# A change to a kernel

A Trainium2 kernel in raw Bass. Each change is traced through the code before it is run; then its result is given, and at the end why.

## The inputs

From the reference program:

~~~python
D_MODEL = 1024
BATCH = 1
SEQ = 512
DEPTH = 1
DEC_BATCH = 8
DEC_SEQ = 4
PAST_LEN = 2048
PAGE_SIZE = 128
N_HEADS = 8
N_KV_HEADS = 2
HEAD_DIM = 64
GQA_GROUP = N_HEADS // N_KV_HEADS
D_ATTN = N_HEADS * HEAD_DIM
D_CONV = D_MODEL - D_ATTN
D_MIX = D_ATTN + D_CONV
D_KV = N_KV_HEADS * HEAD_DIM
D_IN = D_ATTN + 2 * D_KV + 3 * D_CONV
CONV_WIDTH = 3
WINDOW = 128
BLOCK = 128
N_META = 16
N_BUCKETS = 32
MAX_DISTANCE = 128
D_FF = 2816
DN_ALPHA = (2 * DEPTH) ** 0.25
DN_BETA = (8 * DEPTH) ** -0.25
LN_EPS = 1e-5
kernel_name = "hymba_swa_shortconv_macaron_deepnorm_step"
_drawn_inputs = setup_inputs
def setup_inputs(seed: int = 0) -> dict:
    key = jax.random.key(seed)
    ks = jax.random.split(key, 16)
    nrm = lambda k, shape: jax.random.normal(k, shape, jnp.float32)
    x_prompt = nrm(ks[0], (BATCH, SEQ, D_MODEL))
    x_sample = nrm(ks[1], (DEC_BATCH, DEC_SEQ, D_MODEL))
    cache_k = nrm(ks[2], (DEPTH, DEC_BATCH, WINDOW, N_KV_HEADS, HEAD_DIM))
    cache_v = nrm(ks[3], (DEPTH, DEC_BATCH, WINDOW, N_KV_HEADS, HEAD_DIM)) * DN_BETA
    state_conv = nrm(ks[4], (DEPTH, DEC_BATCH, CONV_WIDTH - 1, D_CONV)) * DN_BETA
    meta_tokens = nrm(ks[5], (N_META, D_MODEL))
    rel_bias = 0.5 * nrm(ks[6], (N_BUCKETS, N_HEADS))
    col_scale = jnp.concatenate([
        jnp.ones((D_ATTN + D_KV,), jnp.float32),
        jnp.full((D_KV,), DN_BETA, jnp.float32),
        jnp.ones((2 * D_CONV,), jnp.float32),
        jnp.full((D_CONV,), DN_BETA, jnp.float32)])
    w_in = nrm(ks[7], (DEPTH, D_MODEL, D_IN)) * (D_MODEL ** -0.5) * col_scale
    conv_w = nrm(ks[8], (DEPTH, CONV_WIDTH, D_CONV)) * (CONV_WIDTH ** -0.5)
    attn_sink = nrm(ks[9], (DEPTH, N_HEADS))
    w_out = nrm(ks[10], (DEPTH, D_MIX, D_MODEL)) * (D_MIX ** -0.5) * DN_BETA
    ffn_w_gate = nrm(ks[11], (DEPTH, 2, D_MODEL, D_FF)) * (D_MODEL ** -0.5)
    ffn_w_up = nrm(ks[12], (DEPTH, 2, D_MODEL, D_FF)) * (D_MODEL ** -0.5) * DN_BETA
    ffn_w_down = nrm(ks[13], (DEPTH, 2, D_FF, D_MODEL)) * (D_FF ** -0.5) * DN_BETA
    ln_g = 1.0 + 0.02 * nrm(ks[14], (DEPTH, 3, D_MODEL))
    ln_b = 0.02 * nrm(ks[15], (DEPTH, 3, D_MODEL))
    return {"x_prompt": x_prompt, "x_sample": x_sample, "cache_k": cache_k,
            "cache_v": cache_v, "state_conv": state_conv, "meta_tokens": meta_tokens,
            "rel_bias": rel_bias, "w_in": w_in, "conv_w": conv_w, "attn_sink": attn_sink,
            "w_out": w_out, "ffn_w_gate": ffn_w_gate, "ffn_w_up": ffn_w_up,
            "ffn_w_down": ffn_w_down, "ln_g": ln_g, "ln_b": ln_b}
def setup_inputs(seed=0):
    import zlib
    import numpy as np
    out = dict(_drawn_inputs(seed))
    spreads = {}
    factors = {'meta_tokens': 3.589, 'rel_bias': 3.87, 'attn_sink': 8.0}
    for name, (base, spread) in spreads.items():
        noise = np.random.default_rng([zlib.crc32(name.encode()), seed]).standard_normal(out[name].shape)
        drawn = base * np.exp(spread * noise) if base else spread * noise
        out[name] = __import__('jax').numpy.asarray(drawn.astype(out[name].dtype))
    for name, factor in factors.items():
        out[name] = (out[name] * factor).astype(out[name].dtype)
    return out
~~~

## The kernel

This version passes the check below. Parts that the changes do not touch are left out, as marked.

~~~python
from contextlib import ExitStack
import numpy as np
import concourse.bass as bass
from concourse import mybir
from concourse.alu_op_type import AluOpType as ALU
ACT = mybir.ActivationFunctionType
F32 = mybir.dt.float32
F32R = mybir.dt.float32r
AX_X = mybir.AxisListType.X
P = 128
D_MODEL = 1024
SEQ = 512
N_META = 16
DEC_BATCH = 8
# ... lines 15 to 17 left out
GQA = N_HEADS // N_KV
# ... lines 19 to 22 left out
WINDOW = 128
# ... lines 24 to 30 left out
PROMPT = N_META + SEQ
SAMPLE = DEC_BATCH * DEC_SEQ
TOK = PROMPT + SAMPLE
HALF = TOK // 2
KT = D_MODEL // P
FT = D_FF // P
CT = D_CONV // P
XT = 112
N_XT = TOK // XT
LAST_KEYS = PROMPT - WINDOW
QT = KT // 2
SLOTS = 4
RING = 6
RAWS = 8
N_PAIRS = FT // 2 - 1
# ... lines 46 to 68 left out
UNITS = plan_units()
U_GU = (UNITS.index(("gu", 0, 0)), UNITS.index(("gu", 1, 0)))
# ... lines 71 to 90 left out
        for half in range(2):
# ... lines 92 to 149 left out
def plan_slots():
    ring, last, slot, before = list(range(RING)), {}, [], []
# ... lines 152 to 160 left out
        last[at] = n
# ... lines 162 to 168 left out
def plan_loads():
# ... lines 170 to 176 left out
    last, total, at, before, arrived = {}, [0] * RAWS, {}, {}, {}
# ... lines 178 to 185 left out
        before[n, b] = last.get(r)
        last[r] = (n, b)
# ... lines 188 to 191 left out
LOADS, RAW, LOAD_BEFORE, ARRIVED = plan_loads()
# ... lines 193 to 212 left out
def r_count(L, c):
    return r_at("wo", L - 2 + c // KT, c % KT) if L in (2, 3) else r_at(L // 4, 1, c, L % 2)
# ... lines 215 to 230 left out
def build(nc, x_prompt, x_sample, cache_k, cache_v, state_conv, meta_tokens, rel_bias, w_in, conv_w,
# ... lines 232 to 235 left out
    with ctx:
# ... lines 237 to 240 left out
        x_res = sb("x_res", [P, KT, TOK])
# ... lines 242 to 244 left out
        w_sum = sb("w_sum", [P, SLOTS, KT * P], F32, sums)
# ... lines 246 to 248 left out
        mean_of = sb("mean_of", [P, P])
# ... lines 250 to 253 left out
        ln_sum = sb("ln_sum", [P, 2, HALF])
# ... lines 255 to 329 left out
        banks = ctx.enter_context(nc.psum_tensor("banks", [P, 8, 512], F32))
        acc = [banks[:, i, :] for i in range(4)]
        aux = [banks[:, 4 + i, :] for i in range(4)]
        bias_dram = nc.dram_tensor("bias_dram", (N_HEADS, QMAX, T_W), F32, kind="Internal").ap()
        weights_in = [sem(f"weights_in{i}") for i in range(RAWS)]
# ... lines 335 to 341 left out
        outputs_out = sem("outputs_out")
# ... lines 343 to 357 left out
        blocks_summed = sem("blocks_summed")
# ... lines 359 to 374 left out
        res_biased = sem("res_biased")
# ... lines 376 to 379 left out
        r_done = sem("r_done")
        sum_done = sem("sum_done")
        mean_done = sem("mean_done")
        centered = sem("centered")
# ... lines 384 to 427 left out
        att_done = sem("att_done")
        att_hi = sem("att_hi")
        att_lo = sem("att_lo")
        def cols(half, late=0):
# ... lines 432 to 437 stand in the diff
            return width(L % 2, L >= 2)
        G0, B0, C0 = 0, 24, 48
        def raw(key, k):
            r = RAW[key]
# ... lines 442 to 454 left out
        h0_sb, h1_sb, c22_sb = (silu_g, h_f32), ln_sum, ln_sq
# ... lines 456 to 478 left out
        MIXER_OUTS = 2 + 2 + 2 * DEC_BATCH + 3
# ... lines 480 to 504 left out
        def copy_v_tiles(act, part):
            act.wait_ge(vt_done, part + 1)
            for i, (slot, src, t0, w) in enumerate(V_TILES[part]):
                last = nc.scalar.activation(v_tok[0:w, slot, :], aux[2 + i // 4][0:w, (i % 4) * P:(i % 4 + 1) * P], ACT.Copy)
            last.then_inc(vt_copied, 1)
# ... lines 510 to 521 left out
        def _(sp):
# ... lines 523 to 533 left out
            def pair(f, j):
                for b in ("11", "12", "21", "22"):
                    key = (pair_unit(f, j), b)
                    w = (w_gate if b[0] == "1" else w_up)[0, f].rearrange("(k p) n -> p k n", p=P)
                    k0, n0 = (0 if b[1] == "1" else QT), (2 + 2 * j) * P
# ... lines 539 to 558 left out
            def load_tokens(part):
                for t in X_PARTS[part]:
                    first, end = max(t * XT - N_META, 0), min((t + 1) * XT - N_META, SEQ)
# ... lines 562 to 595 left out
            for n, (kind, c) in enumerate(WI_ORDER):
# ... lines 597 to 599 left out
                if kind == "q":
                    for g in range(N_KV):
                        at = (GQA * g + c) * HEAD_DIM
                        sp.dma_start(raw((n, ""), KT)[:, :, g * HEAD_DIM:(g + 1) * HEAD_DIM],
                                     w_in_k[:, :, at:at + HEAD_DIM]).then_inc(weights_in[r], 16)
                else:
                    at = COL0[kind] + c * P
                    sp.dma_start(raw((n, ""), KT), w_in_k[:, :, at:at + P]).then_inc(weights_in[r], 16)
                if n == U_WI + 7:
# ... lines 609 to 630 left out
                    for new, old in ((new_k_sample, cache_k), (new_v_sample, cache_v)):
                        sp.dma_start(new[0][:, 0:WINDOW - DEC_SEQ], old[0][:, DEC_SEQ:WINDOW]).then_inc(outputs_out, 16)
            for n in range(U_WO, U_GU[1]):
# ... lines 634 to 636 left out
                for g in range(N_KV):
                    src = w_out[0][g * GQA * HEAD_DIM:(g + 1) * GQA * HEAD_DIM, c * P:(c + 1) * P]
                    sp.dma_start(raw((n, ""), KT)[g * HEAD_DIM:(g + 1) * HEAD_DIM, 0:GQA, :],
                                 src.rearrange("(k p) n -> p k n", p=HEAD_DIM)).then_inc(weights_in[r], 16)
                sp.dma_start(raw((n, ""), KT)[:, GQA:KT, :],
                             w_out[0][D_ATTN:, c * P:(c + 1) * P].rearrange("(k p) n -> p k n", p=P)
                             ).then_inc(weights_in[r], 16)
# ... lines 644 to 646 left out
            sp.dma_start(new_k_prompt[0, 0].rearrange("s g e -> s (g e)"), v_tok[:, 10, kv]).then_inc(outputs_out, 16)
            sp.dma_start(new_v_prompt[0, 0].rearrange("s g e -> s (g e)"), v_tok[:, 11, kv]).then_inc(outputs_out, 16)
            for new, at in ((new_k_sample, 12), (new_v_sample, 9)):
                for b in range(DEC_BATCH):
                    sp.dma_start(new[0, b, WINDOW - DEC_SEQ:].rearrange("t g e -> t (g e)"),
                                 v_tok[b * DEC_SEQ:(b + 1) * DEC_SEQ, at, kv]).then_inc(outputs_out, 16)
            sp.wait_ge(ut_copied, 3)
            for j in range(2):
                sp.dma_start(new_conv_sample[0][:, j, :], u_rows[:, j, :]).then_inc(outputs_out, 16)
            sp.dma_start(new_conv_prompt[0, 0], u_rows[0:2, 2, :]).then_inc(outputs_out, 16)
            feed_forward(1)
            for half in range(2):
                d, g = y_units(half, False), y_units(half, True)
                for t, b in d[:2] + g[:1] + d[2:] + g[1:]:
# ... lines 661 to 664 left out
                    first, end = max(t0, N_META), min(t0 + w, PROMPT)
                    sp.dma_start(y_prompt[0, first - N_META:end - N_META, feats],
                                 y_rows[first - t0:end - t0, t, feats]).then_inc(outputs_out, 16)
                    n_out += 1
                    if t0 + w > PROMPT:
                        sp.dma_start(y_sample.rearrange("b t n -> (b t) n")[:, feats],
                                     y_rows[PROMPT - t0:w, t, feats]).then_inc(outputs_out, 16)
                        n_out += 1
            sp.wait_ge(outputs_out, 16 * n_out)
        @block.tensor
        def _(pe):
            def products(out, w, ks, rhs_hi, rhs_lo, n, t0=0, ends=(0, KT - 1)):
                hi, lo = split_hi(w, KT), split_lo(w, KT)
                for t, k in enumerate(ks, t0):
                    for w, x in ((hi, rhs_hi), (hi, rhs_lo), (lo, rhs_hi)):
                        mm = nc.tensor.matmul(out[:, 0:n], w[:, t, :], x(k),
                                              start=(k == ends[0] and w is hi and x is rhs_hi),
                                              stop=(k == ends[1] and w is lo))
                return mm
# ... lines 684 to 690 left out
                return operands(x_hi, x_lo, half, late)
            def ln_mean(L):
                half = L % 2
                pe.wait_ge(sum_done, sum_count(L, KT - 2))
# ... lines 695 to 703 stand in the diff
                if L >= 1:
                    pe.wait_ge(std_done, L)
                nc.tensor.matmul(aux[1][:, 0:ln_width(L)], mean_of[:, :], ln_sum[:, L % 2, 0:ln_width(L)], start=True, stop=False)
                nc.tensor.matmul(aux[1][:, 0:ln_width(L)], mean_of[:, :], squares_of(L, 4),
                                 start=False, stop=True).then_inc(var_done, 1)
            def transpose_rows(half, chunks):
                order = ([(t, c) for t in range(3) for c in range(KT)] if half == 0 else
                         [(t, c) for c in chunks for t in range(3, 6)])
                for t, c in order:
                    pe.wait_ge(r_done, r_count(4 + half, c))
                    _, t0, w = Y_TILES[t]
                    tr = nc.tensor.transpose(y_bank(t, c // 4)[0:w, (c % 4) * P:(c % 4 + 1) * P],
                                             x_res[:, c, t0:t0 + w], ident[:, :])
                    if c + 1 in [end for _, end in STAT_PARTS]:
                        tr.then_inc(rows_t, 1)
            def unit_pair(n, accs, half, x0, run=1, chunks=range(KT)):
                x = x_operands(half, 0)
                for k0 in chunks[::run]:
                    for u in range(2):
                        if k0 == 0:
                            unit_split(n + u)
                        for k in range(k0, k0 + run):
                            pe.wait_ge(x_ready, x0 + k + 1)
                            mm = products(accs[u], n + u, range(k, k + 1), *x, t0=k)
                        if k == KT - 1:
                            mm.then_inc(steps_done, 1)
            def parameters():
# ... lines 731 to 733 left out
                nc.tensor.transpose(aux[0][:, 0:60], param_rows[:, :], ident[0:60, 0:60]).then_inc(params_t, 1)
                nc.tensor.matmul(aux[1][0:N_HEADS, 0:T_W], rel_tab[:, :], hot[:, :],
                                 start=True, stop=True).then_inc(params_t, 1)
            def gate_up_first(f):
# ... lines 738 to 743 left out
                else:
                    for v in range(4):
                        n = U_GU[f] + v
                        unit_split(n)
                        pe.wait_ge(r_done, r_count(3, KT - 4 + v))
                        for k in range(KT):
# ... lines 750 to 757 stand in the diff
                for u in (0, 2):
                    pe.wait_ge(silu_done, 4 * f + u // 2 + 1)
                    pe.wait_ge(h_done, 4 * f + u // 2 + 1)
                    unit_pair(U_GU[f] + u, acc[u:u + 2], 1, KT if f == 0 else 2 * KT + KT * 3)
                    if f == 0 and u == 0:
                        parameters()
            def pair_step(f, j, s):
                n, q, off = pair_unit(f, j) + s, N_PAIRS * f + j, N_META * f
# ... lines 766 to 768 left out
                if s == 0:
# ... lines 770 to 773 left out
                    elif j in (A_PAIRS, A_PAIRS + 1):
                        pe.wait_ge(r_done, r_at(f, 0, 6 + j - A_PAIRS, 1))
                    else:
                        pe.wait_ge(h0_done, q - 1)
                elif s == 1:
                    out, c0, b = z, off, lambda t, k: t[0][:, QT + k, off:HALF]
                    if not fresh:
                        pe.wait_ge(c11_done, q)
                    elif j:
                        pe.wait_ge(r_done, r_at(f, 0, 5, 1))
# ... lines 784 to 789 stand in the diff
                elif s == 2:
                    out, c0, b = x, 0, lambda t, k: t[1][:, 1, k, :]
                    pe.wait_ge(p1_copied, q + 1)
                    if j == 0:
                        pe.wait_ge(combo_ready, 4 * f + 1)
                elif s == 3:
# ... lines 796 to 798 left out
                    elif j:
                        pe.wait_ge(r_done, r_at(f, 0, 4, 1))
                    elif f:
                        pe.wait_ge(std_done, 4)
                        pe.wait_ge(centered, 4 * KT)
# ... lines 804 to 813 left out
                elif s == 5:
                    out, c0, b = y, 0, lambda t, k: t[0][:, QT + k, HALF:TOK]
# ... lines 816 to 823 left out
                for ab in range(2):
                    for k in range(QT):
                        for w, t in ((hi, (x_hi, t_hi)), (hi, (x_lo, t_lo)), (lo, (x_hi, t_hi))):
                            mm = nc.tensor.matmul(out[:, ab, c0:HALF], w[:, k, ab * P:(ab + 1) * P], b(t, k),
                                                  start=(new and k == 0 and w is hi and t[0] is x_hi),
                                                  stop=(k == QT - 1 and w is lo), skip_group_check=not new)
                mm.then_inc(steps_done, 1)
            def down_part(n, c, half):
# ... lines 832 to 835 left out
                for k in range(k0, k1):
                    for w, h in ((hi, h_hi), (hi, h_lo), (lo, h_hi)):
                        mm = nc.tensor.matmul(out, w[:, k - k0, c * P:(c + 1) * P], h[:, k, cols(half, f)],
# ... lines 839 to 848 left out
            def down_both(f, chunk, cp):
                n0 = UNITS.index(("dn", f, chunk, cp, 0, None))
                q = N_PAIRS * f + (N_PAIRS if chunk else A_PAIRS)
                for ku in range(KU):
                    pe.wait_ge(lo_ready, n0 + ku + 1)
                    if cp == 0:
                        hidden_made(f, chunk, ku)
                    for c in range(2):
                        for half in range(2):
                            if ku == 0:
# ... lines 859 to 862 left out
                                else:
                                    pe.wait_ge(r_done, r_at(f, 0, 2 * cp - 4 + c, half))
                            mm = down_part(n0 + ku, c, half)
                            if ku == KU - 1:
                                mm.then_inc(steps_done, 1)
                    if ku < KU - 1:
                        mm.then_inc(steps_done, 1)
            def down_half(f, cp, half):
                n0 = UNITS.index(("dn", f, 1, cp, 0, half))
                for c in range(2):
                    if cp > 1:
                        pe.wait_ge(r_done, r_at(f, 1, 2 * cp - 2 + c, half))
                    elif half:
                        pe.wait_ge(r_done, r_at(f, 1, KT - 2 + c, 0))
                    else:
                        pe.wait_ge(h0_done, N_PAIRS * (f + 1) - 1)
                    for ku in range(KU):
                        pe.wait_ge(lo_ready, n0 + ku + 1)
                        mm = down_part(n0 + ku, c, half)
# ... lines 882 to 929 left out
            def wi_step(m):
# ... lines 931 to 940 left out
                for k in range(KT):
                    mm = products(acc[z_bank(m)], n, range(k, k + 1), *x, t0=k)
# ... lines 943 to 967 left out
            def scores(a):
# ... lines 969 to 971 left out
                if b == "s":
# ... lines 973 to 975 left out
                    for i in range(4):
                        rows = slice(32 * i, 32 * i + 32)
                        mm = nc.tensor.matmul(aux[0][rows, 0:WINDOW], q_diag[:, g, rows], kc_t[:, 4 * g + i, :],
                                              start=True, stop=True)
                else:
# ... lines 981 to 987 left out
                    for h in range(GQA):
                        mm = nc.tensor.matmul(aux[h // 2][0:nq, (h % 2) * 256:(h % 2) * 256 + la + nq],
                                              q_t[head, h, q0:q0 + nq], k_t[head, q0 - la:q0 + nq],
                                              start=True, stop=True)
                mm.then_inc(scores_done, 1)
# ... lines 993 to 1009 left out
            def values(a):
# ... lines 1011 to 1016 left out
                if b == "s":
# ... lines 1018 to 1021 left out
                    for i in range(4):
                        rows = slice(32 * i, 32 * i + 32)
                        mm = nc.tensor.matmul(acc[3][:, rows], vc[:, 4 * g + i, :], p_t[:, 0, rows],
                                              start=False, stop=i == 3)
                else:
# ... lines 1027 to 1031 left out
                    mm = nc.tensor.matmul(acc[3][:, 0:GQA * nq], v_tok[0:nq, 2 * b, :], p_t[0:nq, 1, 0:GQA * nq],
                                          start=not la, stop=True)
                mm.then_inc(att_done, 1)
# ... lines 1035 to 1056 left out
            for k in range(WO_STEPS):
# ... lines 1058 to 1062 left out
                if k >= 3 and k != 11:
                    pe.wait_ge(r_done, r_count(2, wo_before(k)))
# ... lines 1065 to 1067 left out
                mix = operands(mix_hi, mix_lo, half, 1)
                products(acc[wo_bank(k)], n, range(0, 2), *mix)
                if k == 8:
                    ln_mean(2)
# ... lines 1072 to 1077 stand in the diff
                if k == 6:
                    pe.wait_ge(pt_copied, 2 * len(ITEMS))
                    for ch in range(CT):
                        for j in range(2):
                            nc.tensor.transpose(aux[2 + j][0:DEC_BATCH, ch * P:(ch + 1) * P],
                                                u_s[:, ch, :, DEC_SEQ + j], ident[:, :])
                        tr = nc.tensor.transpose(aux[1][0:2, ch * P:(ch + 1) * P],
# ... lines 1085 to 1089 left out
        def _(act):
            def weight_hi(n):
                k = tiles_of(n) * P
                act.wait_ge(weights_in[RAW[n, ""]], ARRIVED[n, ""])
# ... lines 1094 to 1096 left out
            def block_hi(f, j, s):
                n0 = pair_unit(f, j)
                n = n0 + s
                src = split_sum(n) if s == 2 else raw((n0, ("11", "12", None, "21", "11", "12", "22")[s]), 1)
                if s in (0, 1, 6):
# ... lines 1102 to 1108 stand in the diff
            def next_hi(n):
                if n is None:
                    return
                if UNITS[n][0] == "st":
                    block_hi(*UNITS[n][1:])
                else:
                    weight_hi(n)
            def silu(f, half, ab, first=False):
                m = 4 * f + 2 * half + ab
                act.wait_ge(steps_done, DONE["gu", f, 2 * ab, half])
                if m >= 2 or not first:
                    act.wait_ge(h_done, m - 1)
                nc.scalar.activation(silu_g[:, ab, 0:width(half, f)], acc[2 * ab][:, 0:width(half, f)], ACT.Silu).then_inc(silu_done, 1)
            def hidden_hi(f, half, ab):
                m = 4 * f + 2 * half + ab
                act.wait_ge(h_done, m + 1)
                nc.scalar.activation(h_hi[:, ab, cols(half, f)], h_f32[:, ab, 0:width(half, f)], ACT.Copy).then_inc(h_hi_done, 1)
            def combination_hi(f, i):
                act.wait_ge(combined, 4 * f + i + 1)
                if i < 3:
                    dst = t_hi[:, i, :, :]
                else:
                    act.wait_ge(steps_done, FREE[U_GU[f] + 3])
                    dst = x_hi[:, 0:QT, HALF:TOK]
                nc.scalar.activation(dst, t_raw[:, i, :, :], ACT.Copy).then_inc(combo_hi, 1)
            def gate_up_first(f, ahead=0):
                n = U_GU[f] + 4
                if ahead < 1:
                    silu(f, 0, 0, first=f == 0)
                hidden_hi(f, 0, 0)
# ... lines 1139 to 1168 stand in the diff
                act.wait_ge(steps_done, FREE[n])
                if s == 0:
                    if j == 0:
                        act.wait_ge(h_done, 4 * f + 4)
                    elif j == 1:
                        act.wait_ge(h_ready, 4 * f + 4)
                    else:
                        act.wait_ge(h0_ready, q - 1)
                    nc.scalar.activation(h0_sb[q % 2][:, :, :], x, ACT.Copy).then_inc(p1_copied, 1)
                elif s == 2:
                    if j:
                        act.wait_ge(h1_done, q)
                    elif f:
                        act.wait_ge(var_done, 4)
                    nc.scalar.activation(h1_sb[:, :, :], x, ACT.Copy).then_inc(u2_copied, 1)
                else:
                    if j:
                        act.wait_ge(h1_done, q)
                    nc.scalar.activation(c22_sb[:, :, :], y, ACT.Copy).then_inc(p5_copied, 1)
            def pair_step(f, j, s):
                n, q, off = pair_unit(f, j) + s, N_PAIRS * f + j, N_META * f
                h0 = h0_sb[q % 2]
                if s == 3 or (s in (0, 2) and j):
                    product_copy(f, j, s)
# ... lines 1193 to 1198 left out
                next_hi(following(n))
# ... lines 1200 to 1205 left out
            def ln_square(L, chunks=range(KT)):
                for c in chunks:
                    act.wait_ge(centered, KT * L + c + 1)
                    if c < 4 and 3 * L + c // 2:
                        act.wait_ge(sq_pool, 3 * L + c // 2)
                    nc.scalar.activation(squares_of(L, c), x_res[:, c, ln_cols(L)], ACT.Square).then_inc(squared, 1)
            def sqrt_table(L):
                nc.scalar.activation(warm[:, L:L + 1], eps[:, :], ACT.Sqrt)
            def ln_std(L):
# ... lines 1215 to 1217 left out
                nc.scalar.activation(rstd[:, 0:ln_width(L)], aux[1][:, 0:ln_width(L)], ACT.Sqrt, bias=eps[:, :]).then_inc(std_done, 1)
# ... lines 1219 to 1224 left out
            def bias_residual(L, chunks):
                for c in chunks:
                    act.wait_ge(x_ready, KT * (2 + L) + c + 1)
                    b = B0 + 8 * (L // 2) + c
                    x = x_res[:, c, ln_cols(L)]
                    nc.scalar.activation(x, x, ACT.Identity, bias=coef[:, b:b + 1]).then_inc(res_biased, 1)
# ... lines 1231 to 1241 left out
            def down(f):
                units = down_units(f, 1)
                for i, n in enumerate(units):
# ... lines 1245 to 1252 left out
                    next_hi(following(n))
                    if f == 0 and e in LN_PIECES:
                        ln_hi(0, LN_PIECES[e][2:])
                    if f == 0 and e in (7, 8):
                        bias_residual(0, range(4 * (e - 7), 4 * (e - 6)))
                    if f == 1 and e == 3:
                        for t in range(3):
                            rows_std(t)
                    if f == 1 and e == 5:
                        rows_norm(*y_units(0, True)[0])
# ... lines 1263 to 1268 stand in the diff
                    silu(f, 0, 0)
# ... lines 1270 to 1276 stand in the diff
                        act.wait_ge(bias_out, 16)
                    for s in range(7):
                        pair_step(f, j, s)
                for n in down_units(f, 0):
                    next_hi(following(n))
                for j in range(A_PAIRS, N_PAIRS):
# ... lines 1283 to 1286 left out
            def token_copy(part, c):
                cs = x_cols(part)
                act.wait_ge(xt_done, KT * part + c + 1)
                nc.scalar.activation(x_res[:, c, cs], x_bank(part, c)[:, 0:cs.stop - cs.start], ACT.Copy).then_inc(x0_act, 1)
            def token_hi(part, c):
                cs = x_cols(part)
                act.wait_ge((x0_dve, x0_act)[c % 2], (KT * part + c) // 2 + 1)
                nc.scalar.activation(x_hi[:, c, cs], x_res[:, c, cs], ACT.Copy).then_inc(x_hi_done, 1)
# ... lines 1295 to 1332 left out
            def copy_probs(a):
# ... lines 1334 to 1337 left out
                if b == "s":
                    nc.scalar.activation(p_t[:, 0, 0:P], aux[2][:, 0:P], ACT.Copy).then_inc(pt_copied, 1)
                    nc.scalar.activation(p_t[0:SAMPLE, 1, 0:P], aux[3][0:SAMPLE, 0:P], ACT.Copy).then_inc(pt_copied, 1)
# ... lines 1341 to 1345 left out
                nc.scalar.activation(p_t[0:nq, 1, 0:GQA * nq], aux[3][0:nq, 0:GQA * nq], ACT.Copy).then_inc(pt_copied, 1)
# ... lines 1347 to 1419 left out
            for k in range(WO_STEPS):
# ... lines 1421 to 1431 left out
                if k == 6:
                    act.wait_ge(ut_done, 1)
                    for j in range(2):
                        nc.scalar.activation(u_rows[:, j, :], aux[2 + j][0:DEC_BATCH, :], ACT.Copy).then_inc(ut_copied, 1)
                    nc.scalar.activation(u_rows[0:2, 2, :], aux[1][0:2, :], ACT.Copy).then_inc(ut_copied, 1)
# ... lines 1437 to 1447 left out
        def _(dve):
            def weight_lo(n):
# ... lines 1450 to 1453 left out
                nc.vector.tensor_tensor(split_lo(n, 1)[:, 0, 0:k], raw((n, ""), 1)[:, 0, 0:k],
                                        split_hi(n, 1)[:, 0, 0:k].bitcast(F32), ALU.subtract).then_inc(lo_ready, 1)
            def block_sum(f, j, i):
                n0, q = pair_unit(f, j), N_PAIRS * f + j
                a11, a12, a21, a22 = [raw((n0, b), 1) for b in ("11", "12", "21", "22")]
                s2 = split_sum(n0 + 2)
                if i == 0:
                    dve.wait_ge(weights_in[RAW[n0, "21"]], ARRIVED[n0, "21"])
                    out, a, b, op = a11, a11, a21, ALU.subtract
                elif i == 1:
                    dve.wait_ge(weights_in[RAW[n0, "22"]], ARRIVED[n0, "22"])
                    out, a, b, op = a21, a21, a22, ALU.add
                elif i == 2:
                    dve.wait_ge(blocks_summed, 4 * q + 1)
                    dve.wait_ge(weights_in[RAW[n0, "22"]], ARRIVED[n0, "22"])
                    if BEFORE[n0 + 2] is not None:
                        dve.wait_ge(steps_done, FREE[BEFORE[n0 + 2]])
# ... lines 1471 to 1476 stand in the diff
                n0 = pair_unit(f, j)
                n = n0 + s
                src = split_sum(n) if s == 2 else raw((n0, ("11", "12", None, "21", "11", "12", "22")[s]), 1)
                dve.wait_ge(hi_ready, n + 1)
                nc.vector.tensor_tensor(split_lo(n, 1), src, split_hi(n, 1).bitcast(F32), ALU.subtract).then_inc(lo_ready, 1)
            def next_lo(n):
                if n is None:
                    return
                if UNITS[n][0] != "st":
# ... lines 1486 to 1498 stand in the diff
                dve.wait_ge(silu_done, m + 1)
                dve.wait_ge(steps_done, DONE["gu", f, 2 * ab + 1, half])
                if m >= 2 or not first:
                    dve.wait_ge(h_hi_done, m - 1)
                    dve.wait_ge(h_ready, m - 1)
                w = width(half, f)
                nc.vector.scalar_tensor_tensor(h_f32[:, ab, 0:w], silu_g[:, ab, 0:w], 0.5, acc[2 * ab + 1][:, 0:w],
                                               ALU.mult, ALU.mult).then_inc(h_done, 1)
            def hidden_lo(f, half, ab):
                m = 4 * f + 2 * half + ab
                dve.wait_ge(h_hi_done, m + 1)
                nc.vector.tensor_tensor(h_lo[:, ab, cols(half, f)], h_f32[:, ab, 0:width(half, f)],
                                        h_hi[:, ab, cols(half, f)].bitcast(F32), ALU.subtract).then_inc(h_ready, 1)
# ... lines 1512 to 1519 stand in the diff
                nc.vector.tensor_tensor(t_raw[:, i, :, :], a, b, ALU.subtract).then_inc(combined, 1)
            def combination_lo(f, i):
                dve.wait_ge(combo_hi, 4 * f + (1, 0, 2, 3)[i] + 1)
                lo, hi = ((t_lo[:, i, :, :], t_hi[:, i, :, :]) if i < 3 else
                          (x_lo[:, 0:QT, HALF:TOK], x_hi[:, 0:QT, HALF:TOK]))
                nc.vector.tensor_tensor(lo, t_raw[:, i, :, :], hi.bitcast(F32), ALU.subtract).then_inc(combo_ready, 1)
            def gate_up_first(f, ahead=0):
                n = U_GU[f] + 4
                if ahead < 1:
                    hidden(f, 0, 0, first=f == 0)
                hidden_lo(f, 0, 0)
# ... lines 1531 to 1558 stand in the diff
                x, y, z = pair_banks(j)
                h0, tiles = h0_sb[q % 2], pair_tiles(j)
                if s == 1:
                    dve.wait_ge(steps_done, FREE[n])
# ... lines 1563 to 1578 left out
                next_lo(following(n))
# ... lines 1580 to 1584 left out
                elif s == 6:
                    dve.wait_ge(h1_hi_done, q + 1)
                    nc.vector.tensor_tensor(h_lo[:, tiles, HALF:TOK], h1_sb[:, :, :],
                                            h_hi[:, tiles, HALF:TOK].bitcast(F32), ALU.subtract).then_inc(h1_ready, 1)
                    dve.wait_ge(h0_hi_done, q + 1)
                    nc.vector.tensor_tensor(h_lo[:, tiles, off:HALF], h0[:, :, off:HALF],
                                            h_hi[:, tiles, off:HALF].bitcast(F32), ALU.subtract).then_inc(h0_ready, 1)
            def residual_first(f, c, half):
                dve.wait_ge(steps_done, DONE[f, 0, c, half])
                x = x_res[:, c, cols(half, f)]
                nc.vector.scalar_tensor_tensor(x, x, ALPHA, banks[:, down_bank(0, c, half), 0:width(half, f)],
                                               ALU.mult, ALU.add).then_inc(r_done, 1)
            def residual(L, c, bank, step, first=False, last=False):
                half = L % 2
                dve.wait_ge(steps_done, step)
                x = x_res[:, bass.ds(c, 1), ln_cols(L)]
                a = banks[:, bank, 0:ln_width(L)].unsqueeze(1)
                s = ln_sum[:, half:half + 1, 0:ln_width(L)]
                if L in (2, 3):
                    nc.vector.scalar_tensor_tensor(x, x, ALPHA, a, ALU.mult, ALU.add).then_inc(r_done, 1)
# ... lines 1605 to 1611 stand in the diff
                    if L >= 2:
                        dve.wait_ge(var_done, L - 1)
                    nc.vector.tensor_tensor(s, x_res[:, bass.ds(0, 1), ln_cols(L)], x, ALU.add).then_inc(sum_done, 2)
                else:
                    dve.wait_ge(sum_done, sum_count(L, c - 1))
                    nc.vector.tensor_tensor(s, s, x, ALU.add).then_inc(sum_done, 1)
            def ln_center(L, chunks=range(KT)):
# ... lines 1619 to 1625 stand in the diff
                    dve.wait_ge(squared, KT * L + c + 1)
                    if c >= 6:
                        dve.wait_ge(sq_dve, 3 * L + c - 5)
                    nc.vector.tensor_tensor(s, s, squares_of(L, c), ALU.add).then_inc(sq_dve, 1)
            def ln_rstd(L):
                dve.wait_ge(std_done, L + 1)
                nc.vector.reciprocal(rstd[:, 0:ln_width(L)], rstd[:, 0:ln_width(L)]).then_inc(rstd_done, 1)
                dve.wait_ge(rstd_done, L + 1)
            def ln_scale(L, chunks):
                for c in chunks:
                    x = x_res[:, c, ln_cols(L)]
                    g = G0 + 8 * (L // 2) + c
                    nc.vector.scalar_tensor_tensor(x, x, coef[:, g:g + 1], rstd[:, 0:ln_width(L)], ALU.mult, ALU.mult
                                                   ).then_inc(scaled, 1)
            def ln_lo(L, chunks):
                for c in chunks:
                    b = B0 + 8 * (L // 2) + c
                    dve.wait_ge(x_hi_done, KT * (2 + L) + c + 1)
                    nc.vector.scalar_tensor_tensor(x_lo[:, c, ln_cols(L)], x_res[:, c, ln_cols(L)],
                                                   coef[:, b:b + 1], x_hi[:, c, ln_cols(L)].bitcast(F32),
                                                   ALU.add, ALU.subtract).then_inc(x_ready, 1)
# ... lines 1647 to 1670 left out
            def rows_gain(half, i):
# ... lines 1672 to 1675 left out
                nc.vector.scalar_tensor_tensor(y_rows[0:w, t, feats], y_bank(t, b)[0:w, :], row_mv[0:w, t, 0:1],
                                               g_row[0:w, feats], ALU.subtract, ALU.mult).then_inc(rows_gained, 1)
# ... lines 1678 to 1685 left out
            def down_first(f):
                if f:
                    dve.wait_ge(res_biased, 4 * KT)
# ... lines 1689 to 1695 left out
            def down(f):
                for i, n in enumerate(down_units(f, 1)):
# ... lines 1698 to 1711 left out
                    if half is not None and ku == KU - 1:
                        c = 2 * cp + 1
                        residual(4 * f + half, c, down_bank(1, c, half), DONE[f, 1, c, half], last=c == KT - 1)
                    if f == 0 and e in LN_PIECES:
                        ln_apply(0, LN_PIECES[e][:2])
                    next_lo(following(n))
# ... lines 1718 to 1736 left out
            def parameters():
                dve.wait_ge(params_t, 1)
                nc.vector.tensor_copy(coef[:, 0:60], aux[0][:, 0:60]).then_inc(coef_ready, 1)
                dve.wait_ge(params_t, 2)
                nc.vector.tensor_tensor(bias_row[:, :], bias_row[:, :], aux[1][0:N_HEADS, 0:T_W], ALU.add
# ... lines 1742 to 1755 stand in the diff
                        pair_step(f, j, s)
                down_first(f)
                for j in range(A_PAIRS, N_PAIRS):
                    for s in range(7):
                        pair_step(f, j, s)
                down(f)
            nc.vector.memset(mean_of[:, :], 1.0 / D_MODEL).then_inc(memset_done, 1)
            nc.vector.memset(eps[:, :], LN_EPS).then_inc(memset_done, 1)
            nc.vector.memset(warm[:, 0:1], 0.0).then_inc(r_done, R_FREE)
            def token_copy(part, c):
                cs = x_cols(part)
                dve.wait_ge(xt_done, KT * part + c + 1)
                nc.vector.tensor_copy(x_res[:, c, cs], x_bank(part, c)[:, 0:cs.stop - cs.start]).then_inc(x0_dve, 1)
            def token_lo(part, c):
                cs = x_cols(part)
                dve.wait_ge(x_hi_done, KT * part + c + 1)
                nc.vector.tensor_tensor(x_lo[:, c, cs], x_res[:, c, cs], x_hi[:, c, cs].bitcast(F32), ALU.subtract
# ... lines 1773 to 1800 left out
            def conv_input(m):
# ... lines 1802 to 1808 left out
                if half == 0:
                    last = nc.vector.tensor_tensor(u_p[:, c, 2:2 + HALF], cg, src[:, 0:HALF], ALU.mult)
                else:
                    n = PROMPT - HALF
                    nc.vector.tensor_tensor(u_p[:, c, 2 + HALF:2 + PROMPT], cg[:, 0:n], src[:, 0:n], ALU.mult)
                    last = nc.vector.tensor_tensor(
                        u_s[:, c, :, 2:2 + DEC_SEQ], cg[:, n:HALF].rearrange("p (b t) -> p b t", b=DEC_BATCH),
                        src[:, n:HALF].rearrange("p (b t) -> p b t", b=DEC_BATCH), ALU.mult)
                last.then_inc(z_dve, 1)
            def gate(m):
# ... lines 1819 to 1830 left out
                nc.vector.tensor_tensor(mix_lo[:, 4 + c, cols(half, 1)], h_f32[:, e % 2, 0:w],
                                        mix_hi[:, 4 + c, cols(half, 1)].bitcast(F32), ALU.subtract).then_inc(gated_lo, 1)
            def mask_and_max(a):
# ... lines 1834 to 1848 left out
                else:
                    q0, nq = BLOCKS[b]
                    first = WINDOW - min(WINDOW, q0)
                    for i in range(2):
                        s = aux[i][0:rows, :].rearrange("p (h s) -> p h s", h=2)[:, :, 0:span]
                        last = nc.vector.scalar_tensor_tensor(
# ... lines 1855 to 1865 left out
            def denominators(a):
# ... lines 1867 to 1873 left out
                for h in range(heads):
                    p = probs[0:rows, a % 3, h, 0:span]
                    last = nc.vector.tensor_scalar(p, p, r_den[0:rows, a % 3, h:h + 1], None, ALU.mult)
# ... lines 1877 to 1910 left out
            for m in range(len(WI_STEPS)):
# ... lines 1912 to 1919 left out
                if m == AB - 1:
                    dve.wait_ge(z_act, z_count(AB - 1, "act"))
                    dve.wait_ge(zero_done, 2)
                    for kv in range(N_KV):
                        rows = slice(kv * HEAD_DIM, (kv + 1) * HEAD_DIM)
                        for h in range(GQA):
                            dst = q_diag[rows, :, :].rearrange("p j (b g t) -> p (j b) g t", b=4, t=DEC_SEQ)[:, :, GQA * kv + h]
                            last = nc.vector.tensor_copy(
# ... lines 1928 to 1969 left out
        def _(pool):
# ... lines 1971 to 1983 left out
            def convolve(e):
# ... lines 1985 to 1991 left out
                for j in range(3):
                    w = C0 + CT * j + c
                    at = half * HALF + j
                    last = nc.gpsimd.tensor_scalar(taps[:, j, 0:n], u_p[:, c, at:at + n], coef[:, w:w + 1], None, ALU.mult)
                    if half:
                        last = nc.gpsimd.tensor_scalar(
# ... lines 1998 to 2047 left out
~~~

## The check

Each version is built for the chip and then run in the instruction-level simulator with its race detector on. The run must end, and the outputs must be finite and agree with the reference within bounds. A version can fail by a data race, a semaphore race, a deadlock, NaN or inf, wrong values, a read of memory that it has not written, or a refusal by the build. The simulator fills memory that was never written with NaN and refuses most reads of bytes that still belong to an earlier tile. The race detector takes semaphore waits and drains, with what follows from them, as order. Queue order serves between TensorE's matmuls and transposes, except in the row-tile case below; on another engine it does not order a compute instruction's write after an earlier compute instruction's read, whatever the distance. It also counts as data races, when nothing orders them, two engines on one PSUM bank and 32-partition quadrant, reads included; two matmuls from different row tiles of one tiling mode into one bank and quadrant; and two Pool instructions in which different Q7 cores both read or both write the same 16 partitions, the cores being counted from each operand's start partition. A wait on an engine's compute instruction covers its earlier compute instructions. Most reads of SBUF or PSUM bytes last written under another tensor's name are refused, padding included.

## Change 1, to the kernel above

~~~diff
--- before.py
+++ after.py
@@ -432,6 +432,8 @@
             return slice(N_META if late and not half else half * HALF, (half + 1) * HALF)
         def width(half, late=0):
             return cols(half, late).stop - cols(half, late).start
+        def mean_bank(L):
+            return aux[3] if L == 3 else aux[0]
         def ln_cols(L):
             return cols(L % 2, L >= 2)
         def ln_width(L):
@@ -695,9 +697,15 @@
                 pe.wait_ge(r_done, r_count(L, KT - 1))
                 if L >= 1:
                     pe.wait_ge(centered, KT * L)
-                nc.tensor.matmul(aux[0][:, 0:ln_width(L)], mean_of[:, :], ln_sum[:, half, 0:ln_width(L)], start=True, stop=False)
-                nc.tensor.matmul(aux[0][:, 0:ln_width(L)], mean_of[:, :], x_res[:, KT - 1, ln_cols(L)],
+                nc.tensor.matmul(mean_bank(L)[:, 0:ln_width(L)], mean_of[:, :], ln_sum[:, half, 0:ln_width(L)], start=True, stop=False)
+                nc.tensor.matmul(mean_bank(L)[:, 0:ln_width(L)], mean_of[:, :], x_res[:, KT - 1, ln_cols(L)],
                                  start=False, stop=True).then_inc(mean_done, 1)
+            def ln_mean_part(L, c):
+                pe.wait_ge(r_done, r_count(L, c))
+                mm = nc.tensor.matmul(mean_bank(L)[:, 0:ln_width(L)], mean_of[:, :], x_res[:, c, ln_cols(L)],
+                                      start=c == 0, stop=c == KT - 1)
+                if c == KT - 1:
+                    mm.then_inc(mean_done, 1)
             def ln_var(L):
                 pe.wait_ge(sq_pool, 3 * (L + 1))
                 pe.wait_ge(sq_dve, 3 * (L + 1))
@@ -750,8 +758,10 @@
                             if v == 0:
                                 pe.wait_ge(x_ready, 4 * KT + k + 1)
                             mm = products(acc[v], n, range(k, k + 1), *x_operands(0, f), t0=k)
+                            if (v, k) == (0, 1):
+                                ln_mean_part(3, KT - 2)
                             if (v, k) == (0, 3):
-                                ln_mean(3)
+                                ln_mean_part(3, KT - 1)
                             if (v, k) == (2, 2):
                                 ln_var(3)
                         mm.then_inc(steps_done, 1)
@@ -784,6 +794,7 @@
                     elif f:
                         pe.wait_ge(ut_copied, 3)
                         pe.wait_ge(pt_copied, 2 * len(ITEMS))
+                        pe.wait_ge(centered, 4 * KT)
                     else:
                         pe.wait_ge(x0_dve, KT)
                         pe.wait_ge(x0_act, KT)
@@ -1072,6 +1083,8 @@
                 if k == 10:
                     pe.wait_ge(ut_copied, 3)
                     ln_var(2)
+                if k >= 10:
+                    ln_mean_part(3, k - 10)
                 products(acc[wo_bank(k)], n, range(2, KT), *mix, t0=2).then_inc(steps_done, 1)
                 if k in (1, 3, 5):
                     attention_slot((len(WI_STEPS) - AB + k) // 2)
@@ -1102,7 +1115,7 @@
                     key = (n0, ("11", "12", "22")[s // 1 if s < 2 else 2])
                     act.wait_ge(weights_in[RAW[key]], ARRIVED[key])
                 else:
-                    act.wait_ge(blocks_summed, 4 * (N_PAIRS * f + j) + ({4: 1, 2: 2, 5: 3, 3: 4} if j == 0 else {4: 1, 3: 2, 2: 3, 5: 4})[s])
+                    act.wait_ge(blocks_summed, 4 * (N_PAIRS * f + j) + ({4: 1, 2: 2, 3: 3, 5: 4} if j == 0 else {4: 1, 3: 2, 2: 3, 5: 4})[s])
                 if BEFORE[n] is not None:
                     act.wait_ge(steps_done, FREE[BEFORE[n]])
                 nc.scalar.activation(split_hi(n, 1), src, ACT.Copy).then_inc(hi_ready, 1)
@@ -1139,30 +1152,33 @@
                 if ahead < 2:
                     silu(f, 0, 1, first=f == 0)
                 hidden_hi(f, 0, 1)
-                next_hi(n)
-                next_hi(n + 1)
-                if f:
-                    bias_residual(3, range(KT))
-                    silu(f, 1, 0)
-                    combination_hi(f, 1)
-                else:
+                if f == 0:
+                    next_hi(n)
+                    next_hi(n + 1)
                     combination_hi(f, 1)
                     silu(f, 1, 0)
-                combination_hi(f, 0)
+                    combination_hi(f, 0)
+                    next_hi(n + 2)
+                else:
+                    bias_residual(3, range(0, QT))
+                    silu(f, 1, 0)
+                    bias_residual(3, range(QT, KT))
+                    next_hi(n + 2)
+                    combination_hi(f, 1)
+                    combination_hi(f, 0)
+                hidden_hi(f, 1, 0)
+                silu(f, 1, 1)
+                next_hi(n + 3)
+                product_copy(f, 0, 0)
+                hidden_hi(f, 1, 1)
+                combination_hi(f, 2)
+                next_hi(n + 4)
+                next_hi(n + 5)
+                product_copy(f, 0, 2)
+                combination_hi(f, 3)
                 if f == 0:
                     act.wait_ge(table_ready, 1)
                     act.dma_start(bias_dram, bias_row[:, :].unsqueeze(1).to_broadcast([N_HEADS, QMAX, T_W])).then_inc(bias_out, 16)
-                next_hi(n + 2)
-                hidden_hi(f, 1, 0)
-                next_hi(n + 3)
-                silu(f, 1, 1)
-                product_copy(f, 0, 0)
-                combination_hi(f, 2)
-                hidden_hi(f, 1, 1)
-                next_hi(n + 4)
-                product_copy(f, 0, 2)
-                combination_hi(f, 3)
-                next_hi(n + 5)
             def product_copy(f, j, s):
                 n, q = pair_unit(f, j) + s, N_PAIRS * f + j
                 x, y, z = pair_banks(j)
@@ -1263,6 +1279,9 @@
                         rows_norm(*y_units(0, True)[1])
             def feed_forward(f):
                 if f == 1:
+                    act.wait_ge(outputs_out, 16 * MIXER_OUTS)
+                    next_hi(U_GU[1] + 4)
+                    next_hi(U_GU[1] + 5)
                     ln_square(3)
                     sqrt_table(3)
                     ln_std(3)
@@ -1270,7 +1289,6 @@
                     ln_hi(3, range(0, 4))
                     silu(f, 0, 1)
                     ln_hi(3, range(4, KT))
-                    act.wait_ge(outputs_out, 16 * MIXER_OUTS)
                 gate_up_first(f, ahead=f + 1)
                 for j in range(A_PAIRS):
                     if f == 0 and j == A_PAIRS - 1:
@@ -1471,6 +1489,7 @@
                     out, a, b, op = s2, a22, a11, ALU.subtract
                 else:
                     dve.wait_ge(blocks_summed, 4 * q + (2 if j == 0 else 3))
+                    dve.wait_ge(weights_in[RAW[n0, "12"]], ARRIVED[n0, "12"])
                     out, a, b, op = a12, a12, s2, ALU.subtract
                 nc.vector.tensor_tensor(out, a, b, op).then_inc(blocks_summed, 1)
             def block_lo(f, j, s):
@@ -1486,13 +1505,12 @@
                     weight_lo(n)
                     return
                 _, f, j, s = UNITS[n]
-                if s == 2:
+                if s == 2 and j:
                     block_sum(f, j, 2)
                     block_sum(f, j, 3)
                 block_lo(f, j, s)
-                if s == 1:
+                if s == 1 and j:
                     block_sum(f, j, 0)
-                if s == (2 if j == 0 else 1):
                     block_sum(f, j, 1)
             def hidden(f, half, ab, first=False):
                 m = 4 * f + 2 * half + ab
@@ -1512,8 +1530,8 @@
             def combination(f, i):
                 b11, b12 = x_res[:, 0:QT, 0:HALF], x_res[:, 0:QT, HALF:TOK]
                 b21, b22 = x_res[:, QT:KT, 0:HALF], x_res[:, QT:KT, HALF:TOK]
-                if f and i == 0:
-                    dve.wait_ge(res_biased, 4 * KT)
+                if f and i < 2:
+                    dve.wait_ge(res_biased, 3 * KT + (QT if i == 0 else KT))
                 if i in (1, 3):
                     dve.wait_ge(combined, 4 * f + (1 if i == 1 else 2))
                 a, b = ((b12, b11), (b22, t_raw[:, 0, :, :]), (b22, b12), (b21, t_raw[:, 1, :, :]))[i]
@@ -1531,28 +1549,37 @@
                 if ahead < 2:
                     hidden(f, 0, 1, first=f == 0)
                 hidden_lo(f, 0, 1)
-                next_lo(n)
-                if f:
+                if f == 0:
+                    next_lo(n)
+                    next_lo(n + 1)
+                    block_sum(f, 0, 0)
+                    combination(f, 0)
+                    combination(f, 1)
+                    combination_lo(f, 1)
+                    block_sum(f, 0, 2)
                     hidden(f, 1, 0)
-                next_lo(n + 1)
-                combination(f, 0)
-                combination(f, 1)
-                if f == 0:
+                else:
+                    block_sum(f, 0, 2)
+                    combination(f, 0)
                     hidden(f, 1, 0)
-                combination_lo(f, 1)
+                    combination(f, 1)
+                    next_lo(n + 1)
+                    combination_lo(f, 1)
+                next_lo(n + 2)
+                combination_lo(f, 0)
+                block_sum(f, 0, 1)
+                hidden(f, 1, 1)
+                next_lo(n + 3)
                 if f == 0:
                     parameters()
-                next_lo(n + 2)
                 hidden_lo(f, 1, 0)
-                combination_lo(f, 0)
-                next_lo(n + 3)
-                hidden(f, 1, 1)
                 combination(f, 2)
+                block_sum(f, 0, 3)
                 combination_lo(f, 2)
                 next_lo(n + 4)
                 combination(f, 3)
+                next_lo(n + 5)
                 hidden_lo(f, 1, 1)
-                next_lo(n + 5)
                 combination_lo(f, 3)
             def pair_step(f, j, s):
                 n, q, off = pair_unit(f, j) + s, N_PAIRS * f + j, N_META * f
@@ -1605,7 +1632,7 @@
                 else:
                     dve.wait_ge(r_done, r_at(L // 4, 0, c, half))
                     nc.vector.tensor_tensor(x, x, a, ALU.add).then_inc(r_done, 1)
-                if last or L >= 4 or first:
+                if last or L >= 3 or first:
                     return
                 dve.wait_ge(r_done, r_count(L, c))
                 if c == 1:
@@ -1619,7 +1646,7 @@
                 dve.wait_ge(mean_done, L + 1)
                 for c in chunks:
                     x = x_res[:, c, ln_cols(L)]
-                    nc.vector.tensor_tensor(x, x, aux[0][:, 0:ln_width(L)], ALU.subtract).then_inc(centered, 1)
+                    nc.vector.tensor_tensor(x, x, mean_bank(L)[:, 0:ln_width(L)], ALU.subtract).then_inc(centered, 1)
             def ln_sum_squares(L):
                 s = squares_of(L, 4)
                 for c in range(5, KT):
@@ -1742,14 +1769,16 @@
                                         ).then_inc(table_ready, 1)
             def feed_forward(f):
                 if f == 1:
+                    dve.wait_ge(outputs_out, 16 * MIXER_OUTS)
+                    next_lo(U_GU[1] + 4)
                     ln_center(3)
                     ln_sum_squares(3)
+                    block_sum(f, 0, 0)
                     ln_rstd(3)
                     hidden(f, 0, 0)
                     ln_apply(3, range(0, 4))
                     hidden(f, 0, 1)
                     ln_apply(3, range(4, KT))
-                    dve.wait_ge(outputs_out, 16 * MIXER_OUTS)
                 gate_up_first(f, ahead=f + 1)
                 for j in range(A_PAIRS):
                     for s in range(7):
~~~

### Trace

1. The hunks in order.
- `mean_bank(L)`: `aux[3]` (bank 7) for L=3, else `aux[0]` (bank 4).
- `ln_mean` uses it. The new `ln_mean_part(3, c)` adds one chunk of `x_res` per matmul, with `r_done` in and `mean_done` out.
- `gate_up_first` (PE): parts 6 and 7 replace `ln_mean(3)`.
- `pair_step` s=1: added `centered` 4*KT = 32.
- Wo steps k>=10: part k-10.
- `block_hi`: the `blocks_summed` map for j=0 becomes {4:1, 2:2, 3:3, 5:4}.
- ACT `gate_up_first` is reordered. `feed_forward(1)` waits `outputs_out` first, then splits units U_GU[1]+4 and +5.
- `block_sum` 3 waits for raw "12". `next_lo` issues the j=0 sums no longer.
- `combination` has split `res_biased` waits.
- DVE `gate_up_first` issues the sums itself. `residual` skips `ln_sum` for L=3. `ln_center` reads `mean_bank`. `feed_forward(1)` moves its wait and adds `next_lo` and `block_sum(f, 0, 0)`.

2. Does the mean for L=3 get all its chunks? `WO_STEPS` is not printed. `ln_mean(2)` at k=8 and the f=1 waits `r_count(3, KT - 4 + v)` fit 16 steps, half 1 being steps 8 to 15. Then k=10..15 gives c=0..5, and gate/up adds c=6 at (0,1) and c=7 at (0,3). Start is on c=0, stop and the `mean_done` increment on c=7. That makes eight chunks and one increment, so `mean_done` reaches 4 as `ln_center(3)` asks.

3. Is bank 7 free from k=10? The last readers before it are the `p_t` copies (waited at k=6 with `pt_copied`) and the `u_rows` copy from `aux[3]` (waited by `ut_copied` 3 at k=10, just above the part). `wo_bank` is left out. The f=1 waits on chunks 4 to 7 before `acc[0..3]` suggest that it stays in acc. `ln_var` writes `aux[1]`. Later writers into z for j=0, f=1 meet the new `pe.wait_ge(centered, 4 * KT)`. The Trainium skill's PSUM page says `first_mm` clears bits of its own bank and written quadrants only, so groups in other banks leave this one alone.

4. `ln_mean(3)` lost three waits. `centered` 24 guarded bank 4, which L=3 no longer uses. `sum_done` guarded `ln_sum`, now unread by the mean. `r_done` is kept per part. Is `sum_count` upset by the missing increments? L=3 was the last user, since L>=4 already returned. `ln_sum[:, 1]` is next used for squares. `ln_square(3)` waits `centered`, which follows `mean_done` 4, and that covers the PE reads before it.

5. Can the parts deadlock? k=10 needs the residual of step 8, and k=15 that of step 13. Each residual needs its own completed step. The DVE Wo loop is left out, so its order cannot be shown. No printed line makes `residual` wait on a step two later.

6. Early units for f=1: ACT takes U_GU[1]+4 and +5 before `ln_square(3)`. The ring has RING = 6 places, and U_GU[1]..+3 hold four of them, which fits two free places. `outputs_out` is now waited ahead of both the ACT and the DVE write. The mixer's output DMAs precede `feed_forward(1)` on SP, so that wait does not need later FFN progress in the printed lines.

7. Sum counts for j=0, q=0. For f=0 DVE issues sum 0, sum 2, sum 1, sum 3, making 1, 2, 3, 4. For f=1 the order is the same. ACT wants s=4 at 1 (a11), s=2 at 2, s=3 at 3 (a21), s=5 at 4 (a12). All match. Sum 3 waits 4q+2, which is sum 2. Sum 1 overwrites a21 after sum 0 read it, and sum 2's wait on 4q+1 lies between them.

8. Overwrites of raw blocks: for f=1, `next_lo(n + 1)` reads a12 after sum 2, and sum 3 overwrites a12. `next_lo(n + 3)` between them waits `hi_ready` for s=3, which ACT gave only after `blocks_summed` 4q+3. That is sum 1, issued after the a12 read, so the overwrite is ordered.

9. `combination(1, 0)` reads chunks 0..3 only and waits 24+4 = 28. `bias_residual(3, range(0, QT))` reaches 28. i=1 waits 32, and i=2, 3 follow it. ACT issues the second half after `silu(f, 1, 0)`, which needs PE's first half-1 pair and no later combination. This finishes.

10. The life of the sum s2. Before, for s=2, the order was `block_sum(f, j, 2)`, `block_sum(f, j, 3)`, `block_lo(f, j, s)`: both uses of s2 by sums came ahead of the lo write. Now for j=0 it is `block_sum(f, 0, 2)`, then `next_lo(n + 2)`, and much later `block_sum(f, 0, 3)`, whose operands are `a12, a12, s2`. Does `split_lo(n0+2)` share bytes with `split_sum(n0+2)`?

11. Evidence on that sharing. `w_sum = sb("w_sum", [P, SLOTS, KT * P], F32, sums)` carries a fourth argument that looks like a placement, while `x_res` and `ln_sum` have none. It has the four slots of the split weights, though only one sum per pair is alive. Sum 2 waits `steps_done, FREE[BEFORE[n0 + 2]]`, PE's last use of the slot's previous split unit, yet PE never reads a sum. It cannot be the hi half, because `block_lo` still needs s2 after hi is written. So s2 fits as an overlay of the slot's lo half, with `block_lo` subtracting in place. The defining lines of `sums` and `split_sum` are left out, so this is inferred, not shown.

12. Under that overlay, f=0, j=0: sum 2 writes 4 KiB per partition as `w_sum`. ACT makes hi, and `next_lo(n + 2)` writes lo over the same bytes under the lo tensor's name. `block_sum(0, 0, 3)` then reads them as `w_sum`. The waits (`blocks_summed` 2, `weights_in` for "12") are met and restore nothing. The read of bytes last written under another name is refused. Were the name the same, a12 would lose lo instead of the sum, giving wrong values.

13. Weighing: the sum counts, bias waits and raw overwrites close on printed lines; the mean bank rests also on the left-out `WO_STEPS` and `wo_bank`. The moved sum 3 is the one read whose source may have been replaced, on every schedule, already in f=0. The forecast is a refused read at `block_sum(0, 0, 3)`, with wrong values as the alternative. It passes if `w_sum` lies apart from the lo slots.

Verdict before the run: it reads memory that it has not written, or goes out of bounds (chance of passing: 36 in 100).

### Result

The version read memory that it had not written, or went out of bounds.

~~~text
RuntimeError: Attempt to read data for sbuf tensor w_sum (id: 9) accessed memory that's potentially conflicting with
  - w_lo (line 238, 
~~~

## Trying a fix

Steps 10 to 12 found it: the refused read of `w_sum` (id 9) is operand `s2` of `block_sum(f, 0, 3)`, replaced in `w_lo` by `next_lo(n + 2)`. The message is cut after line 238. Sum 3 must precede that write and follow `next_lo(n + 1)`.

~~~diff
--- before.py
+++ after.py
@@ -1116,5 +1116,5 @@
                     act.wait_ge(weights_in[RAW[key]], ARRIVED[key])
                 else:
-                    act.wait_ge(blocks_summed, 4 * (N_PAIRS * f + j) + ({4: 1, 2: 2, 3: 3, 5: 4} if j == 0 else {4: 1, 3: 2, 2: 3, 5: 4})[s])
+                    act.wait_ge(blocks_summed, 4 * (N_PAIRS * f + j) + ({4: 1, 2: 2, 5: 3, 3: 4} if j == 0 else {4: 1, 3: 2, 2: 3, 5: 4})[s])
                 if BEFORE[n] is not None:
                     act.wait_ge(steps_done, FREE[BEFORE[n]])
@@ -1491,4 +1491,5 @@
                     dve.wait_ge(blocks_summed, 4 * q + (2 if j == 0 else 3))
                     dve.wait_ge(weights_in[RAW[n0, "12"]], ARRIVED[n0, "12"])
+                    dve.wait_ge(lo_ready, n0 + 2)
                     out, a, b, op = a12, a12, s2, ALU.subtract
                 nc.vector.tensor_tensor(out, a, b, op).then_inc(blocks_summed, 1)
@@ -1566,4 +1567,6 @@
                     next_lo(n + 1)
                     combination_lo(f, 1)
+                block_sum(f, 0, 3)
+                dve.wait_ge(blocks_summed, 4 * N_PAIRS * f + 3)
                 next_lo(n + 2)
                 combination_lo(f, 0)
@@ -1575,5 +1578,4 @@
                 hidden_lo(f, 1, 0)
                 combination(f, 2)
-                block_sum(f, 0, 3)
                 combination_lo(f, 2)
                 next_lo(n + 4)
~~~

Sum 3 now reads `s2` before the lo write, and its completion is waited. The order of the sums is 0, 2, 3, 1, so s=5 takes count 3 and s=3 count 4. For f=1, sum 2 precedes `next_lo(n + 1)`, so the `lo_ready` wait guards the overwrite of a12. Each new wait is for earlier DVE work and adds no cycle. What remains is a fault elsewhere, in left-out slot or bank plans. Chance of passing: 80 in 100.

The patched version passed the check.

The pass confirms that sum 3 had to precede `next_lo(n + 2)`; the message names no instruction, and the patched version was not run on a chip. The patch cures the fault but adds more order than needed. The `lo_ready` wait repeats order that the sum waits give, except for j=0 of f=1. In the kernel at the top, which passes, no printed wait on sum 3 stands before the lo write of `block_lo`; its `hi_ready` wait needs only sum 2. No run tested either wait alone. Sum 3's late place is given up.

## Why change 1 failed

The deciding rule, that most reads of bytes last written under another tensor's name are refused, is the checker's; the overlap comes from the message. Before the change, `next_lo` issued both sums for s=2 ahead of `block_lo`, so the temporary was still whole at its last reader. A chip would be harmed too (not run): if the slot's lo half lies exactly on the sum, which the left-out lines decide, a12 would lose the low remainder instead of the sum, giving a wrong weight for s=5.

The trace in hindsight. The forecast was right, by the real cause. Steps 10 to 12 decided it: the old order of sum 3 before `block_lo`, then the overlay.

Step 4 counts three lost waits and then says itself that `r_done` is kept per part, so only two went, `sum_done` and `centered`.

Step 11 inferred the overlay with its defining lines left out; the message confirms that `w_sum` and `w_lo` share bytes. Steps 2, 3, 5 and 6 leaned on the unseen `WO_STEPS`, `wo_bank`, DVE Wo loop and ring plan; the patched version keeps those parts and passes, which settles them for the simulator only. The counts 28 and 32 in step 9, and 1 to 4 in step 7, recompute correctly for the failing version.

To carry over. When a helper that both reads a temporary and splits it in place is unrolled and its calls are moved, list every reader of the temporary and check that each still comes before the write to the overlaid buffer; semaphore counts that match do not show that the value is still there.
